# A change to a kernel

A Trainium2 kernel in Tile for eight cores. Each change is traced through the code before it is run; then its result is given, and at the end why.

## The inputs

From the reference program:

~~~python
D_MODEL = 2048
BATCH = 1
SEQ = 128
DEPTH = 1
DEC_BATCH = 1
DEC_SEQ = 512
PAST_LEN = 256
GRID_W = 64
HEAD_DIM = 128
ATTN_WIDTH = D_MODEL // 2
NA_HEADS = ATTN_WIDTH // HEAD_DIM
POOL_WIDTH = D_MODEL - ATTN_WIDTH
POOL_GROUPS = 4
POOL_GROUP_WIDTH = POOL_WIDTH // POOL_GROUPS
POOL_WINDOWS = (2, 4, 8, 16)
MIX_WIDTH = ATTN_WIDTH + POOL_WIDTH
IN_WIDTH = 3 * ATTN_WIDTH + POOL_WIDTH
WIN_R_MAX = 8
WIN_C = 16
STRIP_C = 2 * WIN_C
Q_BLOCK = 128
D_FF = ((8 * D_MODEL + 3 * 256 - 1) // (3 * 256)) * 256
EPS = 1e-6
NEG = -1e30
kernel_name = "hybrid_natten_poolmix_flow_step"
_drawn_inputs = setup_float32
def setup_float32(seed: int = 0) -> dict:
    key = jax.random.key(0)
    ks = jax.random.split(key, 24)
    f32 = jnp.float32
    def nrm(k, shape, scale):
        return jax.random.normal(k, shape, f32) * scale
    def gain(k, shape):
        return 1.0 + 0.05 * jax.random.normal(k, shape, f32)
    return {
        "x_prompt": nrm(ks[0], (BATCH, SEQ, D_MODEL), 1.0),
        "x_sample": nrm(ks[1], (DEC_BATCH, DEC_SEQ, D_MODEL), 1.0),
        "cache_k": nrm(ks[2], (DEC_BATCH, DEPTH, PAST_LEN, NA_HEADS, HEAD_DIM), 1.0),
        "cache_v": nrm(ks[3], (DEC_BATCH, DEPTH, PAST_LEN, NA_HEADS, HEAD_DIM), 1.0),
        "c": nrm(ks[4], (DEC_BATCH, D_MODEL), 1.0),
        "c_ctx": nrm(ks[5], (D_MODEL,), 1.0),
        "w_ada": nrm(ks[6], (DEPTH, D_MODEL, 6 * D_MODEL), 0.5 * D_MODEL ** -0.5),
        "b_ada": nrm(ks[7], (DEPTH, 6 * D_MODEL), 0.02),
        "norm1_g": gain(ks[8], (DEPTH, D_MODEL)),
        "w_in": nrm(ks[9], (DEPTH, D_MODEL, IN_WIDTH), D_MODEL ** -0.5),
        "q_norm_g": gain(ks[10], (DEPTH, HEAD_DIM)),
        "k_norm_g": gain(ks[11], (DEPTH, HEAD_DIM)),
        "rpb": nrm(ks[12], (DEPTH, NA_HEADS, 2 * WIN_R_MAX - 1, 2 * WIN_C - 1), 0.1),
        "w_pool": nrm(ks[13], (DEPTH, POOL_GROUPS, POOL_GROUP_WIDTH, POOL_GROUP_WIDTH), POOL_GROUP_WIDTH ** -0.5),
        "pool_scale": gain(ks[14], (DEPTH, POOL_WIDTH)),
        "out_norm_attn_g": gain(ks[15], (DEPTH, ATTN_WIDTH)),
        "out_norm_pool_g": gain(ks[16], (DEPTH, POOL_WIDTH)),
        "w_out": nrm(ks[17], (DEPTH, MIX_WIDTH, D_MODEL), MIX_WIDTH ** -0.5),
        "norm2_g": gain(ks[18], (DEPTH, D_MODEL)),
        "w_gate": nrm(ks[19], (DEPTH, D_MODEL, D_FF), D_MODEL ** -0.5),
        "w_up": nrm(ks[20], (DEPTH, D_MODEL, D_FF), D_MODEL ** -0.5),
        "w_down": nrm(ks[21], (DEPTH, D_FF, D_MODEL), D_FF ** -0.5),
    }
def setup_float32(seed=0):
    import zlib
    import numpy as np
    out = dict(_drawn_inputs(seed))
    spreads = {}
    factors = {'q_norm_g': 7.568,
     'rpb': 7.637,
     'pool_scale': 5.6,
     'out_norm_attn_g': 5.533,
     'out_norm_pool_g': 5.673,
     'norm2_g': 4.224}
    for name, (base, spread) in spreads.items():
        noise = np.random.default_rng([zlib.crc32(name.encode()), seed]).standard_normal(out[name].shape)
        drawn = base * np.exp(spread * noise) if base else spread * noise
        out[name] = __import__('jax').numpy.asarray(drawn.astype(out[name].dtype))
    for name, factor in factors.items():
        out[name] = (out[name] * factor).astype(out[name].dtype)
    return out
def setup_inputs():
    return {k: jnp.asarray(v).astype(jnp.bfloat16) for k, v in setup_float32(0).items()}
~~~

## The kernel

This version passes the check below. Parts that the changes do not touch are left out, as marked.

~~~python
import numpy as np
import ml_dtypes
import concourse.bass as bass
import concourse.tile as tile
from concourse import mybir
BF = mybir.dt.bfloat16
F32 = mybir.dt.float32
AF = mybir.ActivationFunctionType
OP = mybir.AluOpType
AX = mybir.AxisListType
GROUPS = [list(range(8))]
EIGHT = ("core_a", "core_b", "hbm")
K = 1024
# ... lines 14 to 16 left out
P3 = 90 * K
# ... lines 18 to 20 left out
CHUNKS = ([4, 0, 1], [2, 3])
# ... lines 22 to 56 left out
        rows.append(np.concatenate([s[0], s[1], s[2], s[3], p], axis=1))
# ... lines 58 to 70 left out
def kernel(tc: tile.TileContext, ins: dict, outs: list) -> None:
    nc = tc.nc
    V, S, G, PE, SP = nc.vector, nc.scalar, nc.gpsimd, nc.tensor, nc.sync
# ... lines 74 to 85 left out
    with (
        tc.sbuf_pool(name="arena", bufs=1) as ar,
        tc.sbuf_pool(name="keep", bufs=1) as kp,
        tc.psum_pool(name="psum", bufs=1) as pp,
    ):
        def at(off, shape, dt, name, bufs=1):
            return ar.tile(shape, dt, name=name, tag=name, offset=off, bufs=bufs)
        def small(shape, dt, name, bufs=1):
            return kp.tile(shape, dt, name=name, tag=name, bufs=bufs)
        def ps_big():
            return pp.tile([128, 1024], F32, name="ps_s", tag="s", bufs=2)
        def ps_po():
            return pp.tile([128, 512], F32, name="ps_po", tag="po", bufs=1)
        def ps_fill():
            return pp.tile([128, 512], F32, name="ps_fill", tag="fill", bufs=2)
        def ps_tp(shape=(128, 1024), dt=BF):
            return pp.tile(list(shape), dt, name="ps_tp", tag="tp", bufs=1)
        def gather(dst, src, stream):
            dst, src = dst.bitcast(F32), src.bitcast(F32)
            with tc.collective(replica_groups=GROUPS, shared_outs=[dst], sems=1, stream=stream) as cc:
                inc = cc.remote_dma_broadcast_einops(
# ... lines 107 to 112 stand in the diff
        S.dma_start(vecA[16:32, :], ins["c_ctx"][:].rearrange("(k p) -> k p", p=128))
        cst = small([128, 800], BF, "cst")
        G.dma_start(cst[:], consts[:])
        ident = cst[:, 0:128]
        jrev = cst[:, 128:256]
        mk = cst[0:16, 256:544]
        identf = cst[:, 544:800].bitcast(F32)
        G.dma_start(vecA[32:48, :], ins["norm1_g"][:].rearrange("o (k p) -> (o k) p", p=128))
        pid = nc.partition_id()
        x80 = at(P4, [80, 2048], BF, "x80")
        SP.dma_start(x80[0:64, :], ins["x_sample"][0][bass.ds(pid * 64, 64), :])
        SP.dma_start(x80[64:80, :], ins["x_prompt"][0][bass.ds(pid * 16, 16), :])
# ... lines 125 to 133 left out
        mhalf = small([128, 4], F32, "mhalf")
        V.memset(mhalf[:], -0.5)
        onesf = small([128, 128], F32, "onesf")
# ... lines 137 to 145 stand in the diff
            if j not in ada:
                ada[j] = at(P3, [128, 16, 256], BF, "ada", bufs=4)
            for h in (0, 1) if half is None else (half,):
                it = SP.dma_start(
                    ada[j][:, h * 8:h * 8 + 8, :], wada[:, h * 8:h * 8 + 8, bass.ds(pid * 256 + j * 2048, 256)])
            return it
# ... lines 152 to 155 left out
        vecB = small([12, 128], BF, "vecB")
        vecC = small([7, 128], BF, "vecC")
        G.dma_start(
            vecB[0:12, :],
            ins["b_ada"][:].rearrange("o (j r t p) -> (o j) r t p", j=6, r=8, t=2)[:, bass.ds(pid, 1), :, :],
        )
        G.dma_start(vecC[0:2, :], ins["norm2_g"][:].rearrange("o (t p) -> (o t) p", p=128))
        for i, n in enumerate(["out_norm_attn_g", "pool_scale", "out_norm_pool_g", "q_norm_g", "k_norm_g"]):
            G.dma_start(vecC[2 + i:3 + i, :], ins[n][:])
        winu = ins["w_in"][:].rearrange("o (k p) n -> (o p) k n", p=128)
        w_qkv = at(P2, [128, 16, 384], BF, "w_qkv")
        w_u = at(P2 + 12 * K, [128, 16, 256], BF, "w_u")
        winq = ins["w_in"][:].rearrange("o (k p) (j n) -> (o p) k j n", p=128, j=4)
        def load_qkv(a, b):
            for j in range(3):
                SP.dma_start(w_qkv[:, a:b, j * 128:(j + 1) * 128],
                             winq[:, a:b, j, bass.ds(pid * 128, 128)])
        def gate(ap, src, eng=None):
            s3 = src.unsqueeze(2).to_broadcast(list(ap.shape)) if len(ap.shape) == 3 else src
            (V if eng is None else eng).tensor_copy(ap, s3)
# ... lines 176 to 182 stand in the diff
        V.tensor_scalar(ce[:], cT[:, 0:32], -80.0, None, OP.max)
        S.activation(ce[:], ce[:], AF.Exp, scale=-1.0)
        V.tensor_scalar(ce[:], ce[:], 1.0, None, OP.add)
# ... lines 186 to 193 left out
        xn = at(P4 + 4 * K, [80, 2048], BF, "xn")
        r1 = small([80, 1], F32, "r1")
        S.activation(xn[:], x80[:], AF.Square, scale=2048.0 ** -0.5, accum_out=r1[:])
        rsqrt(r1[:])
        V.tensor_scalar(xn[:], x80[:], r1[:, 0:1], None, OP.mult)
        payA = at(P4 + 10 * K + 768, [128, 16, 48], BF, "payA")
        payB = at(P4 + 9 * K + 512, [128, 514], BF, "payB")
        payBv = payB[:, 0:512].rearrange("p (k f) -> p k f", f=32)
        for half in range(2):
# ... lines 203 to 209 stand in the diff
            S.activation(payA[:, ks, 32:48], tv[:, :, 64:80], AF.Copy)
            V.tensor_copy(payBv[:, ks, :], tv[:, :, 32:64])
        hA = at(P4 + 12 * K + 512, [128, 8, 768], BF, "hA")
        hB = at(P4, [128, 8, 514], BF, "hB")
# ... lines 214 to 221 stand in the diff
        adaS = small([128, 6, 2, 2], F32, "adaS")
        def ada_mm(*js, ps=None, prior=None, pe_prior=None):
            ps = ps_fill() if ps is None else ps
# ... lines 225 to 231 stand in the diff
            a, n = min(js), len(js)
            it = V.tensor_tensor(
# ... lines 234 to 236 left out
            if prior is not None:
                after(it, prior)
        ada_mm(1, 0)
        ev1 = small([128, 8, 8], F32, "ev1")
        gather(ev1[:], adaS[:, 0:2, :, :].rearrange("p j t c -> p (j t c)"), "e1")
        wt = small([128, 128], BF, "junk", bufs=2)
# ... lines 243 to 251 stand in the diff
        psop = small([128, 1], F32, "psop")
        psr = small([128, 1], F32, "psr")
# ... lines 254 to 261 left out
        gate(w_qkv[0:1, 2:16, 0:384:128], adaS[0:1, 0, 0, 0:1])
        for (a, b) in ((2, 4), (4, 8), (8, 12), (12, 16)):
# ... lines 264 to 270 stand in the diff
            if eng is V:
                last["V"] = V.tensor_scalar(dst, src, scl, sft, OP.mult, OP.add)
            else:
                last["S"] = S.activation(dst, src, AF.Identity, scale=scl, bias=sft)
# ... lines 275 to 277 left out
        def hview(t, k):
            return hM[:, k, t * 128:(t + 1) * 128]
        qT = at(P5 + 20 * K, [128, 5, 128], BF, "qT")
        kT = at(P5 + 20 * K + 1280, [128, 5, 128], BF, "kT")
        vt = at(P5 + 20 * K + 2560, [128, 5, 128], BF, "vt")
        PG = [(4,), (0, 1), (2, 3)]
        pay_p = [small([128, 130 * len(g)], BF, "pay_p%d" % i) for i, g in enumerate(PG)]
        pay_kv = small([128, 258], BF, "pay_kv")
        def qkv_post(t, ps):
            junk = small([128, 128], BF, "junk", bufs=2)
            st = small([128, 2], F32, "st", bufs=2)
            i0 = S.activation(junk[:], ps[:, 0:128], AF.Square, scale=128.0 ** -0.5, accum_out=st[:, 0:1])
            after(i0, last["S"])
            S.activation(junk[:], ps[:, 128:256], AF.Square, scale=128.0 ** -0.5, accum_out=st[:, 1:2])
            rsqrt(st[:])
            qk = at(P5 + 24 * K, [128, 256], BF, "qk", bufs=2)
            i1 = V.tensor_tensor(qk[:].rearrange("p (j f) -> p j f", j=2),
                                 ps[:, 0:256].rearrange("p (j f) -> p j f", j=2),
                                 st[:].unsqueeze(2).to_broadcast([128, 2, 128]), OP.mult)
# ... lines 297 to 304 stand in the diff
                V.tensor_tensor(pay_kv[:, 0:128], qk[:, 128:256], kgb[:], OP.mult)
                V.tensor_copy(pay_kv[:, 128:256], vt[:, 4, :])
        pqs = ps_big()
        pq = {4: pqs[:, 0:512], 0: pqs[:, 512:1024], 1: ps_po()}
        for k in range(16):
            modulate(hM[:, k, 512:640].rearrange("p (r c) -> p r c", c=16), hA4[:, :, k, 32:48], k, 1, S)
            modulate_pair(hA4, k, 0, V)
            if k == 14:
# ... lines 313 to 319 stand in the diff
        kgb = small([128, 128], BF, "kgb")
        kg_ap = ins["k_norm_g"][:]
        gate(w_u[0:1, 0:16:8, 0:1], hM[0:1, 15, 0:1])
        for h in range(2):
            SP.dma_start(
# ... lines 325 to 327 left out
        gate(kgb[0:1, 0:1], hM[0:1, 15, 0:1])
        SP.dma_start(kgb[:], bass.AP(kg_ap.tensor, 0, [[0, 128], [1, 128]]))
        ck = at(P5 + 28 * K, [128, 2, 128], BF, "ck")
        gate(ck[0:1, 0, 0:1], hM[0:1, 15, 0:1])
        SP.dma_start(ck[:], ins["cache_k"][:].rearrange("a b (t p) h d -> (a b p) t (h d)", p=128))
        wp = small([128, 2, 128], BF, "wp")
        gate(wp[0:1, 0, 0:1], hM[0:1, 15, 0:1])
        SP.dma_start(wp[:], ins["w_pool"][:].rearrange("a b (t p) e -> (a b p) t e", p=128))
        cv = at(P5 + 28 * K + 512, [128, 2, 128], BF, "cv")
        gate(cv[0:1, 0, 0:1], hM[0:1, 15, 0:1])
# ... lines 338 to 340 left out
        band = at(P5 + 8 * K, [128, 2176], BF, "band")
# ... lines 342 to 344 left out
        wg = at(0, [128, 16, 704], BF, "wg")
# ... lines 346 to 353 left out
        def load_late():
            row_store(0, 2)
            order = [last["row"]]
            for t in (4, 0, 1):
                if t == 4:
                    order.append(SP.dma_start(xs[:, t, :], ins["x_prompt"][0][:, bass.ds(pid * 256, 256)]))
                else:
                    order.append(load_xs(t))
            order.append(row_load(0))
            for a, b in zip(order, order[1:]):
                after(b, a)
        def load_xs(t):
            return SP.dma_start(xs[:, t, :], xs_view[:, t * 16:(t + 1) * 16, bass.ds(pid * 256, 256)])
        pqB = ps_big()
        pq2 = {2: pqB[:, 0:512], 3: pqB[:, 512:1024]}
        for t in (4, 0, 1):
            qkv_post(t, pq[t])
        wuT = at(P4, [128, 2, 2048], BF, "wuT")
        w_c = at(P4 + 10 * K + 512, [128, 16, 128], BF, "w_c")
        def wu_T(g, k0):
# ... lines 374 to 380 stand in the diff
            src = tp[:].rearrange("p (c f) -> p c f", c=2)
            if g % 2 == 0:
                V.tensor_copy(wuT[:, :, 512 * g:512 * g + 512], src)
            else:
                S.activation(wuT[:, :, 512 * g:512 * g + 512], src, AF.Copy)
            return it
        def make_wc(g):
            ps = ps_fill()
# ... lines 389 to 395 stand in the diff
                S.activation(dst, ps[:], AF.Copy)
            else:
# ... lines 398 to 404 stand in the diff
            if k in (7, 9, 12, 14):
                last["T", k + 1] = wu_T((7, 9, 12, 14).index(k), k)
# ... lines 407 to 413 stand in the diff
        wu = at(22 * K, [128, 16, 704], BF, "wu")
        usrc = ins["w_up"][:].rearrange("o (k p) n -> (o p) k n", p=128)
        def load_gu(a, b, src=None, which=(0, 1)):
            for (w, d) in [((wg, gsrc), (wu, usrc))[i] for i in which]:
                if src is not None:
                    gate(w[0:1, 0, a:a + src.shape[-1]], src)
                SP.dma_start(w[:, :, a:b], d[:, :, a:b])
        rowg = small([128, 2, 2, 256], F32, "rowg")
        def row_store(gi, j):
            for c in range(2):
                last["row"] = SP.dma_start(row_d[gi][c:c + 1, :].rearrange("o (t p) -> (o p) t", p=128), adaS[:, j, :, c])
        def row_load(gi):
            return SP.dma_start(rowg[:, gi, :, :].rearrange("p c f -> p (c f)"),
# ... lines 427 to 434 left out
        def attention(t):
            for _ in attention_steps(t):
                pass
        def attention_steps(t, order=()):
            order = dict(order)
            def step(n, inst):
                if n in order:
                    after(inst, last[order[n]])
# ... lines 443 to 469 stand in the diff
            nm = small([128, 2], F32, "nm", bufs=2)
            it = V.tensor_reduce(nm[:, 0:1], ps[:, 0:n], AX.X, OP.max, negate=True)
            if t in (2, 3):
                after(it, last["vseq"])
            p = at(P5 + 15 * K, [128, 640], BF, "p", bufs=2)
            S.activation(p[:, 0:n], ps[:, 0:n], AF.Exp, bias=nm[:, 0:1], accum_out=nm[:, 1:2])
            yield
            it = V.reciprocal(nm[:, 1:2], nm[:, 1:2])
            if t in (2, 3):
                after(it, last["vseq"])
            V.tensor_scalar(p[:, 0:n], p[:, 0:n], nm[:, 1:2], None, OP.mult)
# ... lines 481 to 487 stand in the diff
            V.tensor_copy(pT[:, 0:n], tp[:, 0:n])
            yield
            po = ps_po()
            for i in range(nt):
                if i * 128 < nloc:
# ... lines 493 to 499 stand in the diff
            ch = 0 if t in CHUNKS[0] else 1
            i = CHUNKS[ch].index(t)
            pay = pay_a1 if ch else pay_a[t]
            po_ = i * 128 if ch else 0
            S.activation(pay[:, po_:po_ + 128], po[:, 0:128], AF.Copy, scale=vb[:, 14:15])
            sq = small([128, 128], BF, "sq", bufs=2)
# ... lines 506 to 512 stand in the diff
        evp = [at(P4, [128, 8, 130], BF, "evp0"), at(P4 + 2080, [128, 8, 260], BF, "evp1"),
               at(P4 + 6240, [128, 8, 260], BF, "evp2")]
        y0 = at(P5 + 12 * K + 512, [128, 5, 128], BF, "y0")
# ... lines 516 to 522 stand in the diff
        NEIGH = {0: (0, 1, 3), 1: (0, 1, 2), 2: (1, 3, 2), 3: (0, 3, 2)}
        sqp = at(P5 + 25 * K, [128, 640], BF, "sqp")
        def pool(g):
            toks = PG[g]
            n = len(toks) * 128
            ps = ps_fill() if g else ps_big()
# ... lines 529 to 538 stand in the diff
            S.activation(sqp[:, o:o + n], ps[:, 0:n], AF.Square, scale=psr[:, 0:1])
            V.tensor_scalar(pay[:, 0:n], ps[:, 0:n], psop[:, 0:1], None, OP.mult)
            yield
            if g == 0:
                pst, c0 = ps, 512
            else:
                if g == 1:
# ... lines 546 to 552 stand in the diff
            yield
        attention(4)
# ... lines 555 to 566 left out
        next(pl[0])
        y_tile(1)
        next(pl[0])
        y_tile(3)
        y_tile(2)
        next(pl[1])
        next(pl[2])
        next(pl[1])
        next(pl[2])
# ... lines 576 to 582 stand in the diff
        def vseq(inst):
            if "vseq" in last:
                after(inst, last["vseq"])
            last["vseq"] = inst
        def rms(ev, name, late=False):
            n = ev.shape[1]
            rr = small([128, 3], F32, name, bufs=3)
            vseq(V.tensor_reduce(rr[:, 0:n], ev, AX.X, OP.add))
            rsqrt(rr[:, 0:n], late=late)
            return rr
        def rank_sums(ev):
# ... lines 594 to 602 stand in the diff
                                        OP.mult, OP.mult))
            vseq(V.tensor_tensor(x1[:, t, :], ta[:], xs[:, t, :], OP.add))
        def pool_tile(ch, i, rP):
            return pool_tile_b(ch, i, *pool_tile_a(ch, i, rP))
        def pool_tile_a(ch, i, rP):
# ... lines 608 to 616 stand in the diff
            x1b = small([128, 256], BF, "x1b", bufs=2)
            vseq(V.tensor_tensor(x1b[:], tb[:], x1[:, t, :], OP.add))
            return tb, x1b
        def pool_tile_b(ch, i, tb, x1b):
            t = CHUNKS[ch][i]
# ... lines 622 to 628 stand in the diff
            S.activation(pay3[t][:, 0:128], tp[:, 0:128], AF.Copy, scale=s2[:, 0, cnd:cnd + 1])
            S.activation(pay3[t][:, 129:257], tp[:, 128:256], AF.Copy, scale=s2[:, 1, cnd:cnd + 1])
            gather(ev3[ch][:, i], pay3[t][:], "e3%d" % t)
            return t, tb
# ... lines 633 to 641 stand in the diff
        SP.dma_start(wg[:, 8:16, 0:256], gsrc[:, 8:16, 0:256])
# ... lines 643 to 648 stand in the diff
        attn_tile(0, 0, rA4[:, 0:1])
        tile4 = pool_tile_a(0, 0, rP4[:, 0:1])
        rA0 = rms_att0(1, 3)
        ada_mm(4, 3, prior=last["vseq"], pe_prior=last["pm", 4])
# ... lines 653 to 655 left out
        for t in (1, 2, 3):
            V.memset(pay3[t][:, 128:258:129], 0.0)
        for t, cnd in ((4, 1), (0, 0)):
# ... lines 659 to 688 stand in the diff
            rA1 = rms(rank_sums(eva[1][:, :, 256:260]), "rA", late=True)
# ... lines 690 to 696 stand in the diff
            SP.dma_start(outs[2][0, 0].rearrange("t h d -> t (h d)"), ev_kv[:, :, 0:128])
            SP.dma_start(outs[3][0, 0].rearrange("t h d -> t (h d)"), ev_kv[:, :, 128:256])
            dsrc = ins["w_down"][:].rearrange("o (r f) n -> (o r) f n", r=8)
            gate(wd[0:1, :, 0:6:5, 0:1].rearrange("p r t n -> p r (t n)"), pay3[3][0:1, 258:260].bitcast(F32))
            for r in range(8):
                SP.dma_start(wd[:, r, 0:5, :], dsrc[r, 0:640, :].rearrange("(t p) n -> p t n", p=128))
# ... lines 703 to 708 stand in the diff
            [at(P4, [128, 8, 3, 256], BF, "arB0"), at(P4 + 12 * K + 256, [128, 8, 3, 256], BF, "arB1")],
        ]
# ... lines 711 to 716 stand in the diff
            W = nt * w1
            r2 = small([128, 3], F32, "r2", bufs=2)
            red = V.tensor_reduce(
                r2[:, 0:nt], ev3[ch][:, :, :, 258:260].bitcast(F32).rearrange("p i r o -> p i (r o)"),
                AX.X, OP.add)
            if ch == 1:
                tc.add_manual_dep(red.ins, mark.ins.name, mybir.DependencyInfo(
                    mybir.DependencyClass.NoSync, mybir.DependencyReason.DATA), reason="engine order")
            rsqrt(r2[:, 0:nt], late=ch == 1)
            rb = None
# ... lines 727 to 733 stand in the diff
                            wh = at(44 * K, [128, 16, 128], BF, "wh")
# ... lines 735 to 741 stand in the diff
                        gp, up = ps[0:64, 0:512], ps[64:128, 0:512]
# ... lines 743 to 759 stand in the diff
                    if ch == 0:
                        V.tensor_copy(bgu[0:m, ft, 0, :], gp[:, 128:258:129])
                        V.tensor_copy(bgu[0:m, ft, 1, :], up[:, 128:258:129])
                    g1 = at(P3 + 24 * K, [128, 384], F32, "g1", bufs=2)
                    u1 = at(P3 + 27 * K, [128, 384], F32, "u1", bufs=2)
                    sg = at(P3 + 30 * K, [128, 384], BF, "sg", bufs=2)
                    for (d1, src, rr) in ((g1, gp, rb[0:m, 0:n]), (u1, up, rbu[:, 0:n])):
# ... lines 767 to 769 left out
                    spans = ((0, 128, 0), (128, 384, 1)) if ch == 0 else ((0, 256, 1),)
                    for (a, b, cnd) in spans:
                        sa = S.activation(sg[0:m, a:b], g1[0:m, a:b], AF.Silu, bias=bgu[0:m, ft, 0, cnd:cnd + 1])
                        stt = V.scalar_tensor_tensor(
# ... lines 774 to 784 stand in the diff
                        mark = stt
                        ada_mm(5)
                        row_store(1, 5)
                        row_load(1)
                    if ch == 0 and ft == 2:
                        mark0 = (stt, sa)
                dst = arv[ch][grp]
                gather(dst[:].rearrange("p r t f -> p r (t f)"),
                       aw[ch][:, 3 * grp:3 * grp + 3, :].rearrange("p t f -> p (t f)"), "e4%d%d" % (ch, grp))
        nt_last = len(CHUNKS[1]) - 1
        ys_view = outs[1][0].rearrange("(r c) d -> r c d", c=64)
        for ch, toks in enumerate(CHUNKS):
            for i, t in enumerate(toks):
                cnd = 1 if t == 4 else 0
                final = ch == 1 and i == nt_last
                halves = ((0, 128), (128, 256)) if final else ((0, 256),)
                if not final:
                    fo = small([128, 256], BF, "fo", bufs=2)
                fin = at((ch * 3 + i) * 4 * K, [128, 8, 256], BF, "fin%d" % t)
# ... lines 804 to 807 left out
                for hi, (a, b) in enumerate(halves):
                    pd = ps_po() if (i + hi) % 2 == 0 else ps_fill()
                    pd2 = ps_big()
                    w = b - a
# ... lines 812 to 818 stand in the diff
                    tz = small([128, 256], F32, "ta", bufs=2)
                    V.tensor_tensor(tz[:, a:b], pd2[:, 0:w], rowg[:, 1, cnd, a:b], OP.mult)
# ... lines 821 to 827 stand in the diff
                    if final:
                        foh, finh = small([128, 256], BF, "fo", bufs=2)[:, 0:128], fin[:, :, a:b]
                    else:
                        foh, finh = fo[:], fin[:]
                    V.tensor_tensor(foh, ty[:, a:b], x1[:, t, a:b], OP.add)
                    gather(finh, foh, "e5%d%d" % (t, hi))
                SP.dma_start(dst3, fin[:])
~~~

## The check

Each version is built for the chip and then run in the instruction-level simulator with its race detector on. The run must end, and the outputs must be finite and agree with the reference within bounds. A version can fail by a data race, a semaphore race, a deadlock, NaN or inf, wrong values, a read of memory that it has not written, or a refusal by the build. The simulator fills memory that was never written with NaN and refuses most reads of bytes that still belong to an earlier tile. Tile gives a tile its slot at its first write; tiles of one tag take their slots in the order in which the code first writes them, while other ready work may be reordered; a deadlock over slots is found when the kernel is built.

## Change 1, to the kernel above

~~~diff
--- before.py
+++ after.py
@@ -107,6 +107,19 @@
                     dst, src, remote_sem=cc.sems[0], repeat="R p f -> S p R f")
                 cc.wait_inc(cc.sems[0], inc, acquire=[dst])
                 return cc.last_trigger
+        last = {}
+        def after(inst, prior):
+            tc.add_manual_dep(inst.ins, prior.ins.name, mybir.DependencyInfo(
+                mybir.DependencyClass.NoSync, mybir.DependencyReason.DATA), reason="engine order")
+        def chain(it):
+            if last.get("chain"):
+                after(it, last["pe"])
+            last["pe"] = it
+            return it
+        def mm(*a, **kw):
+            return chain(PE.matmul(*a, **kw))
+        def tr(*a):
+            return chain(PE.transpose(*a))
         S.preload_act_table_set("natural_log_exp_and_others")
         vecA = small([48, 128], BF, "vecA")
         S.dma_start(vecA[0:16, :], ins["c"][:].rearrange("o (k p) -> (o k) p", p=128))
@@ -137,9 +150,6 @@
         V.memset(onesf[:], 1.0)
         ones1 = small([128, 1], BF, "ones1")
         V.memset(ones1[:], 1.0)
-        def after(inst, prior):
-            tc.add_manual_dep(inst.ins, prior.ins.name, mybir.DependencyInfo(
-                mybir.DependencyClass.NoSync, mybir.DependencyReason.DATA), reason="engine order")
         wada = ins["w_ada"][:].rearrange("o (k p) n -> (o p) k n", p=128)
         ada = {}
         def load_ada(j, half=None):
@@ -176,7 +186,7 @@
         load_qkv(0, 2)
         SP.dma_start(rp[:, 16:16 + 465], ins["rpb"][:].rearrange("o h a b -> (o h) (a b)"))
         ptA = ps_tp((128, 48))
-        PE.transpose(ptA[:, 0:32], vecA[0:32, :], cst[0:32, 0:32])
+        tr(ptA[:, 0:32], vecA[0:32, :], cst[0:32, 0:32])
         cT = small([128, 48], F32, "cT")
         V.tensor_copy(cT[:, 0:32], ptA[:, 0:32])
         ce = small([128, 32], F32, "ce")
@@ -203,7 +213,7 @@
             tp = ps_tp() if half == 0 else pp.tile([128, 1024], BF, name="ps_fb", tag="fill", bufs=2)
             for kk in range(8):
                 k = half * 8 + kk
-                PE.transpose(tp[:, kk * 80:(kk + 1) * 80], xn[:, k * 128:(k + 1) * 128], cst[0:80, 0:80])
+                tr(tp[:, kk * 80:(kk + 1) * 80], xn[:, k * 128:(k + 1) * 128], cst[0:80, 0:80])
             tv = tp[:, 0:640].rearrange("p (k f) -> p k f", f=80)
             ks = slice(half * 8, half * 8 + 8)
             V.tensor_copy(payA[:, ks, 0:32], tv[:, :, 0:32])
@@ -214,8 +224,8 @@
         hM = at(PH, [128, 16, 640], BF, "hM")
         gather(hA[:], payA[:].rearrange("p k f -> p (k f)"), "xA")
         ptB = ps_tp((128, 64))
-        PE.transpose(ptB[:, 0:12], vecB[:], cst[0:12, 0:12])
-        PE.transpose(ptB[:, 16:64], vecA[:], cst[0:48, 0:48])
+        tr(ptB[:, 0:12], vecB[:], cst[0:12, 0:12])
+        tr(ptB[:, 16:64], vecA[:], cst[0:48, 0:48])
         vb = small([128, 19], F32, "vb")
         V.tensor_copy(vb[:, 0:12], ptB[:, 0:12])
         V.tensor_copy(cT[:, 32:48], ptB[:, 48:64])
@@ -225,7 +235,7 @@
             for j in js:
                 for t in range(2):
                     for k in range(16):
-                        it = PE.matmul(ps[:, 4 * j + 2 * t:4 * j + 2 * t + 2], lhsT=ada[j][:, k, t * 128:(t + 1) * 128],
+                        it = mm(ps[:, 4 * j + 2 * t:4 * j + 2 * t + 2], lhsT=ada[j][:, k, t * 128:(t + 1) * 128],
                                        rhs=sc[:, k, :], start=k == 0, stop=k == 15)
                         if pe_prior is not None:
                             after(it, pe_prior)
@@ -243,9 +253,9 @@
         V.tensor_scalar(wt[:], ident, adaS[:, 0, 0, 0:1], None, OP.mult)
         warm = ps_po()
         for i in range(6):
-            PE.matmul(warm[:], lhsT=wt[:], rhs=cst[:, 0:512], start=True, stop=True)
+            mm(warm[:], lhsT=wt[:], rhs=cst[:, 0:512], start=True, stop=True)
         ptC = ps_tp((128, 8))
-        PE.transpose(ptC[:, 0:7], vecC[:], cst[0:7, 0:7])
+        tr(ptC[:, 0:7], vecC[:], cst[0:7, 0:7])
         V.tensor_copy(vb[:, 12:19], ptC[:, 0:7])
         qs = small([128, 1], F32, "qs")
         V.scalar_tensor_tensor(qs[:], vb[:, 17:18], 128.0 ** -0.5, vb[:, 18:19], OP.mult, OP.mult)
@@ -264,7 +274,6 @@
             load_qkv(a, b)
         hA4 = hA[:].rearrange("p r (k f) -> p r k f", f=48)
         hB4 = hB[:, :, 0:512].rearrange("p r (k f) -> p r k f", f=32)
-        last = {}
         def modulate(dst, src, k, cnd, eng):
             scl = s1[:, cnd, k:k + 1]
             sft = ev1[:, k // 2, (k % 2) * 2 + cnd:(k % 2) * 2 + cnd + 1]
@@ -297,8 +306,8 @@
             after(i1, last["V"])
             S.activation(vt[:, t, :], ps[:, 256:384], AF.Copy)
             tp = ps_tp()
-            PE.transpose(tp[:, 0:128], qk[:, 0:128], ident)
-            PE.transpose(tp[:, 128:256], qk[:, 128:256], ident)
+            tr(tp[:, 0:128], qk[:, 0:128], ident)
+            tr(tp[:, 128:256], qk[:, 128:256], ident)
             V.tensor_copy(qT[:, t, :], tp[:, 0:128])
             V.tensor_scalar(kT[:, t, :], tp[:, 128:256], qs[:, 0:1], None, OP.mult)
             if t == 4:
@@ -313,7 +322,7 @@
                 V.tensor_copy(payB[:, 512:514], hM[:, 14, 0:2])
                 gather(hB[:], payB[:], "xB")
             for t in (4, 0, 1):
-                PE.matmul(pq[t][:, 0:384], lhsT=hview(t, k), rhs=w_qkv[:, k, :], start=k == 0, stop=k == 15)
+                mm(pq[t][:, 0:384], lhsT=hview(t, k), rhs=w_qkv[:, k, :], start=k == 0, stop=k == 15)
         for k in range(16):
             modulate_pair(hB4, k, 2, V if k % 3 < 2 else S)
         chunk = at(P5 + 27 * K, [128, 265], BF, "chunk")
@@ -374,7 +383,7 @@
             tp = pp.tile([128, 1024], BF, name="ps_fb", tag="fill", bufs=2)
             for c in range(2):
                 for kk in range(4):
-                    it = PE.transpose(tp[:, (c * 4 + kk) * 128:(c * 4 + kk + 1) * 128],
+                    it = tr(tp[:, (c * 4 + kk) * 128:(c * 4 + kk + 1) * 128],
                                       w_u[:, 4 * g + kk, c * 128:(c + 1) * 128], ident)
                     if c == 0 and kk == 0:
                         after(it, last["PE", k0])
@@ -389,7 +398,7 @@
             for kk in range(4):
                 k = 4 * g + kk
                 for c in range(2):
-                    PE.matmul(ps[:, kk * 128:(kk + 1) * 128], lhsT=wuT[:, c, k * 128:(k + 1) * 128],
+                    mm(ps[:, kk * 128:(kk + 1) * 128], lhsT=wuT[:, c, k * 128:(k + 1) * 128],
                               rhs=wp[:, c, :], start=c == 0, stop=c == 1)
             dst = w_c[:, 4 * g:4 * g + 4, :].rearrange("p k f -> p (k f)")
             if g % 2 == 0:
@@ -398,7 +407,7 @@
                 V.tensor_copy(dst, ps[:])
         for k in range(16):
             for t in (2, 3):
-                it = PE.matmul(pq2[t][:, 0:384], lhsT=hview(t, k), rhs=w_qkv[:, k, :], start=k == 0, stop=k == 15)
+                it = mm(pq2[t][:, 0:384], lhsT=hview(t, k), rhs=w_qkv[:, k, :], start=k == 0, stop=k == 15)
                 if ("T", k) in last and t == 2:
                     after(it, last["T", k])
                 last["PE", k] = it
@@ -407,7 +416,7 @@
         ckT = at(P5 + 29 * K, [128, 256], BF, "ckT")
         tpc = ps_tp()
         for i in range(2):
-            PE.transpose(tpc[:, i * 128:(i + 1) * 128], ck[:, i, :], ident)
+            tr(tpc[:, i * 128:(i + 1) * 128], ck[:, i, :], ident)
         V.tensor_scalar(ckT[:], tpc[:, 0:256], vb[:, 17:18], 128.0 ** -0.5, OP.mult, OP.mult)
         for t in (2, 3):
             qkv_post(t, pq2[t])
@@ -443,27 +452,27 @@
             ps = ps_big()
             if t == 4:
                 nloc, n = 128, 128
-                PE.matmul(ps[:, 0:128], lhsT=qT[:, 4, :], rhs=kT[:, 4, :], start=True, stop=True)
+                mm(ps[:, 0:128], lhsT=qT[:, 4, :], rhs=kT[:, 4, :], start=True, stop=True)
             else:
                 kts = KEYT[t]
                 nk = len(kts)
                 nloc = nk * 128
                 n = nloc + 256
-                first = PE.matmul(ps[:, 0:nloc], lhsT=qT[:, t, :],
+                first = mm(ps[:, 0:nloc], lhsT=qT[:, t, :],
                                   rhs=kT[:, kts[0]:kts[0] + nk, :], start=True, stop=False)
                 step(0, first)
                 b0 = 16 + (kts[0] - t) * 16
                 c3 = chunk[:]
                 bias_ap = bass.AP(c3.tensor, c3.offset + b0, [list(c3.ap[0]), [16, nk], [31, 8], [1, 16]])
-                PE.matmul(ps[:, 0:nloc], lhsT=jrev, rhs=bias_ap, start=False, stop=False)
+                mm(ps[:, 0:nloc], lhsT=jrev, rhs=bias_ap, start=False, stop=False)
                 m3 = mk
                 mask_ap = bass.AP(m3.tensor, m3.offset + moff[t], [list(m3.ap[0]), [16, nk], [0, 8], [1, 16]])
-                PE.matmul(ps[:, 0:nloc], lhsT=mk[:, 0:128], rhs=mask_ap, start=False, stop=True)
+                mm(ps[:, 0:nloc], lhsT=mk[:, 0:128], rhs=mask_ap, start=False, stop=True)
                 if nk == 2:
-                    PE.matmul(ps[:, nloc:nloc + 256], lhsT=qT[:, t, :], rhs=ckT[:], start=True, stop=True)
+                    mm(ps[:, nloc:nloc + 256], lhsT=qT[:, t, :], rhs=ckT[:], start=True, stop=True)
                 else:
                     for i in range(2):
-                        PE.matmul(ps[:, nloc + i * 128:nloc + (i + 1) * 128], lhsT=qT[:, t, :],
+                        mm(ps[:, nloc + i * 128:nloc + (i + 1) * 128], lhsT=qT[:, t, :],
                                   rhs=ckT[:, i * 128:(i + 1) * 128], start=True, stop=True)
             if t in (2, 3):
                 yield
@@ -481,7 +490,7 @@
             tp = ps_tp()
             nt = n // 128
             for i in range(nt):
-                it = PE.transpose(tp[:, i * 128:(i + 1) * 128], p[:, i * 128:(i + 1) * 128], ident)
+                it = tr(tp[:, i * 128:(i + 1) * 128], p[:, i * 128:(i + 1) * 128], ident)
                 if i == 0:
                     step(1, it)
             pT = at(P5 + 17 * K + 512, [128, 640], BF, "pT", bufs=2)
@@ -493,7 +502,7 @@
                     vv = vt[:, 4 if t == 4 else KEYT[t][i], :]
                 else:
                     vv = cv[:, i - nloc // 128, :]
-                it = PE.matmul(po[:, 0:128], lhsT=vv, rhs=pT[:, i * 128:(i + 1) * 128],
+                it = mm(po[:, 0:128], lhsT=vv, rhs=pT[:, i * 128:(i + 1) * 128],
                                start=i == 0, stop=i == nt - 1)
                 if i == 0:
                     step(2, it)
@@ -506,7 +515,7 @@
             S.activation(sq[:], po[:, 0:128], AF.Square, scale=1.0 / 32)
             yield
             pst = po[:, 256:512]
-            step(3, PE.matmul(pst[:, 0:1], lhsT=sq[:], rhs=ones1[:], start=True, stop=True))
+            step(3, mm(pst[:, 0:1], lhsT=sq[:], rhs=ones1[:], start=True, stop=True))
             so = 256 + 2 * i if ch else 128
             V.tensor_copy(pay[:, so:so + 2].bitcast(F32), pst[:, 0:1])
         eva = [at(P4 + 14 * K + 512, [128, 3, 8, 130], BF, "eva0"), at(P4 + 20 * K + 768, [128, 8, 260], BF, "eva1")]
@@ -516,7 +525,7 @@
         def y_tile(t):
             ps = ps_fill()
             for k in range(16):
-                last["y"] = PE.matmul(ps[:, 0:128], lhsT=hview(t, k), rhs=w_c[:, k, :], start=k == 0, stop=k == 15)
+                last["y"] = mm(ps[:, 0:128], lhsT=hview(t, k), rhs=w_c[:, k, :], start=k == 0, stop=k == 15)
             S.activation(y0[:, t, :], ps[:, 0:128], AF.Copy)
         def send_att(t):
             gather(eva[0][:, CHUNKS[0].index(t)], pay_a[t][:], "e2a%d" % t)
@@ -529,10 +538,10 @@
             for i, t in enumerate(toks):
                 dst = ps[:, i * 128:(i + 1) * 128]
                 if t == 4:
-                    PE.matmul(dst, lhsT=y0[:, 4, :], rhs=band[:, 2048:2176], start=True, stop=True)
+                    mm(dst, lhsT=y0[:, 4, :], rhs=band[:, 2048:2176], start=True, stop=True)
                 else:
                     for j, s in enumerate(NEIGH[t]):
-                        last["pool"] = PE.matmul(dst, lhsT=y0[:, s, :], rhs=band[:, s * 512 + t * 128:s * 512 + (t + 1) * 128],
+                        last["pool"] = mm(dst, lhsT=y0[:, s, :], rhs=band[:, s * 512 + t * 128:s * 512 + (t + 1) * 128],
                                   start=j == 0, stop=j == 2)
             pay = pay_p[g]
             o = (0, 128, 384)[g]
@@ -546,7 +555,7 @@
                     last["pst"] = ps_po()
                 pst, c0 = last["pst"], 2 * g
             for i in range(len(toks)):
-                PE.matmul(pst[:, c0 + i:c0 + 1 + i], lhsT=sqp[:, o + i * 128:o + (i + 1) * 128], rhs=ones1[:],
+                mm(pst[:, c0 + i:c0 + 1 + i], lhsT=sqp[:, o + i * 128:o + (i + 1) * 128], rhs=ones1[:],
                           start=True, stop=True)
             V.tensor_copy(pay[:, n:n + 2 * len(toks)].bitcast(F32), pst[:, c0:c0 + len(toks)])
             gather(evp[g][:], pay[:], "e2p%d" % g)
@@ -576,7 +585,7 @@
         def warm_pe(lhsT, n):
             w = ps_fill()
             for i in range(n):
-                PE.matmul(w[:], lhsT=lhsT, rhs=cst[:, 0:512], start=True, stop=True)
+                mm(w[:], lhsT=lhsT, rhs=cst[:, 0:512], start=True, stop=True)
         x1 = small([128, 5, 256], F32, "x1")
         pay3 = {t: small([128, 260], BF, "pay3_%d" % t) for t in (4, 0, 1, 2, 3)}
         ev3 = [at(P2, [128, 3, 8, 260], BF, "ev3a"), at(P2 + 12 * K + 512, [128, 2, 8, 260], BF, "ev3b")]
@@ -594,9 +603,9 @@
             return ev.bitcast(F32).rearrange("p r t -> p t r")
         def attn_tile(ch, i, rA):
             t = CHUNKS[ch][i]
-            ps = ps_fill()
+            ps = ps_big() if t == 4 else ps_fill()
             for r in range(8):
-                last["am", t] = PE.matmul(ps[:, 0:256], lhsT=eva[0][:, i, r, 0:128] if ch == 0 else eva[1][:, r, i * 128:(i + 1) * 128],
+                last["am", t] = mm(ps[:, 0:256], lhsT=eva[0][:, i, r, 0:128] if ch == 0 else eva[1][:, r, i * 128:(i + 1) * 128],
                                           rhs=w_out[:, r, :], start=r == 0, stop=r == 7)
             ta = small([128, 256], F32, "ta", bufs=2)
             vseq(V.scalar_tensor_tensor(ta[:], ps[:, 0:256], rA, rowg[:, 0, int(t == 4), :],
@@ -608,9 +617,9 @@
             t = CHUNKS[ch][i]
             cnd = int(t == 4)
             g, j = {4: (0, 0), 0: (1, 0), 1: (1, 1), 2: (2, 0), 3: (2, 1)}[t]
-            ps = ps_big() if t in (4, 0) else ps_fill()
+            ps = ps_big() if t == 0 else ps_fill()
             for r in range(8):
-                last["pm", t] = PE.matmul(ps[:, 0:256], lhsT=evp[g][:, r, j * 128:(j + 1) * 128],
+                last["pm", t] = mm(ps[:, 0:256], lhsT=evp[g][:, r, j * 128:(j + 1) * 128],
                                           rhs=w_out[:, 8 + r, :], start=r == 0, stop=r == 7)
             tb = at(P4 + 10 * K + 512, [128, 256], F32, "tb", bufs=3)
             vseq(V.scalar_tensor_tensor(tb[:], ps[:, 0:256], rP, rowg[:, 0, cnd, :], OP.mult, OP.mult))
@@ -622,7 +631,7 @@
             cnd = int(t == 4)
             tp = ps_tp()
             for dt_ in range(2):
-                PE.transpose(tp[:, dt_ * 128:(dt_ + 1) * 128], x1b[:, dt_ * 128:(dt_ + 1) * 128], ident)
+                tr(tp[:, dt_ * 128:(dt_ + 1) * 128], x1b[:, dt_ * 128:(dt_ + 1) * 128], ident)
             junk2 = small([128, 256], BF, "junk2", bufs=2)
             S.activation(junk2[:], x1b[:], AF.Square, scale=2048.0 ** -0.5,
                          accum_out=pay3[t][:, 258:260].bitcast(F32))
@@ -633,9 +642,7 @@
         def add_pool(pairs):
             for t, tb in pairs:
                 after(V.tensor_tensor(x1[:, t, :], tb[:], x1[:, t, :], OP.add), last["vseq"])
-        att2, att3 = (
-            attention_steps(2, {0: "pool", 1: ("am", 1), 2: ("g", 4, 0), 3: ("g", 4, 1)}),
-            attention_steps(3, {0: ("pm", 1), 1: ("g", 0, 0), 2: ("g", 0, 1), 3: ("g", 1, 1)}))
+        att2, att3 = attention_steps(2), attention_steps(3)
         def rms_att0(a, b):
             return rms(eva[0][:, a:b, :, 128:130].bitcast(F32).rearrange("p t r o -> p t (r o)"), "rA")
         gate(wg[0:1, 8, 0:1], pay_p[2][0:1, 258:259])
@@ -643,6 +650,7 @@
         gate(xs[0:1, 2:4, 0:1], pay_p[2][0:1, 258:260])
         load_xs(2)
         load_xs(3)
+        last["chain"] = True
         next(att2)
         rA4 = rms_att0(0, 1)
         rP4 = rms(rank_sums(evp[0][:, :, 128:130]), "rP")
@@ -659,30 +667,39 @@
             V.tensor_copy(pay3[t][:, 128:258:129], adaS[:, 3, :, cnd])
         done = [pool_tile_b(0, 0, *tile4)]
         attn_tile(0, 1, rA0[:, 0:1])
+        gate(wu[0:1, 0, 0:1], x1[0:1, 0, 0:1])
+        SP.dma_start(wu[:, 0:8, 0:256], usrc[:, 0:8, 0:256])
         rP0 = rms(rank_sums(evp[1][:, :, 256:260]), "rP")
-        next(att2)
-        done.append(pool_tile(0, 1, rP0[:, 0:1]))
+        tile0 = pool_tile_a(0, 1, rP0[:, 0:1])
         attn_tile(0, 2, rA0[:, 1:2])
+        done.append(pool_tile_b(0, 1, *tile0))
         tile1 = pool_tile_a(0, 2, rP0[:, 1:2])
+        next(att3)
+        ps01 = [ps_fill(), ps_fill()]
+        def gate_mm(i, ft):
+            for k in range(16):
+                mm(ps01[ft][:, i * 129:(i + 1) * 129], lhsT=wg[:, k, ft * 128:(ft + 1) * 128],
+                   rhs=ev3[0][:, i, k // 2, (k % 2) * 129:(k % 2) * 129 + 129],
+                   start=k == 0, stop=k == 15)
+        gate_mm(0, 0)
         done.append(pool_tile_b(0, 2, *tile1))
         next(att2)
+        gate(wu[0:1, 8, 0:2], pay3[1][0:1, 255:257])
+        SP.dma_start(wu[:, 8:16, 0:256], usrc[:, 8:16, 0:256])
+        load_gu(256, 704, pay3[1][0:1, 255:257])
+        gate_mm(0, 1)
+        next(att2)
+        add_pool(done)
+        gate_mm(1, 0)
+        next(att2)
         next(att3)
+        gate_mm(1, 1)
         next(att3)
-        load_gu(0, 256, pay3[1][0:1, 255:257], which=(1,))
-        load_gu(256, 704, pay3[1][0:1, 255:257])
-        add_pool(done)
-        ps01 = [ps_big(), ps_big()]
-        for i, t in enumerate(CHUNKS[0]):
-            for ft in range(2):
-                for k in range(16):
-                    last["g", t, ft] = PE.matmul(
-                        ps01[ft][:, i * 129:(i + 1) * 129], lhsT=wg[:, k, ft * 128:(ft + 1) * 128],
-                        rhs=ev3[0][:, i, k // 2, (k % 2) * 129:(k % 2) * 129 + 129],
-                        start=k == 0, stop=k == 15)
-                for a, n in {(4, 0): ((att2, 1),), (4, 1): ((att2, 1),), (0, 0): ((att3, 1),),
-                             (0, 1): ((att3, 1),), (1, 1): ((att3, 1),)}.get((t, ft), ()):
-                    for _ in range(n):
-                        next(a, None)
+        next(att2, None)
+        gate_mm(2, 0)
+        next(att3)
+        gate_mm(2, 1)
+        next(att3, None)
         gather(eva[1][:], pay_a1[:], "e2b")
         wd = at(P3, [128, 8, 6, 256], BF, "wd")
         def second_chunk():
@@ -690,7 +707,10 @@
             rP1 = rms(rank_sums(evp[2][:, :, 256:260]), "rP", late=True)
             for i in range(2):
                 attn_tile(1, i, rA1[:, i:i + 1])
-            add_pool([pool_tile(1, i, rP1[:, i:i + 1]) for i in range(2)])
+            yield
+            parts = [pool_tile_a(1, i, rP1[:, i:i + 1]) for i in range(2)]
+            yield
+            add_pool([pool_tile_b(1, i, *parts[i]) for i in range(2)])
             ev_kv = at(P4 + 20 * K, [128, 8, 258], BF, "ev_kv")
             V.tensor_copy(pay_kv[:, 256:258], pay3[3][:, 0:2])
             gather(ev_kv[:], pay_kv[:], "ekv")
@@ -703,6 +723,8 @@
             for h in range(2):
                 SP.dma_start(wd[64 * h:64 * h + 64, h:8:2, 5, :],
                              dsrc[h:8:2, 640:704, :].rearrange("r p n -> p r n"))
+            yield
+        second = second_chunk()
         aw = [at(P5 + 19 * K, [128, 6, 384], BF, "awA"), at(P5 + 24 * K, [128, 6, 256], BF, "awB")]
         arv = [
             [at(PH, [128, 8, 3, 384], BF, "arA0"), at(P5, [128, 8, 3, 384], BF, "arA1")],
@@ -711,6 +733,7 @@
         bgu = small([128, 6, 2, 2], F32, "bgu")
         FT = ([0, 1, 2], [3, 4, 5])
         for ch, toks in enumerate(CHUNKS):
+            last["chain"] = ch == 0
             nt = len(toks)
             n = nt * 128
             w1 = 129 if ch == 0 else 128
@@ -727,7 +750,7 @@
             for grp in range(2):
                 for slot, ft in enumerate(FT[grp]):
                     early = ch == 0 and ft < 2
-                    ps = ps01[ft] if early else ps_big()
+                    ps = ps_big()
                     m = 64 if ft == 5 else 128
                     if ft == 5:
                         if ch == 0:
@@ -735,7 +758,7 @@
                             after(V.tensor_copy(wh[:, :, 0:64], wg[:, :, 640:704]), mark0[0])
                             after(S.activation(wh[:, :, 64:128], wu[:, :, 640:704], AF.Copy), mark0[1])
                         for k in range(16):
-                            last["gu", 5] = PE.matmul(
+                            last["gu", 5] = mm(
                                       ps[:, 0:W], lhsT=wh[:, k, :],
                                       rhs=ev3[ch][:, :, k // 2, (k % 2) * 129:(k % 2) * 129 + w1],
                                       start=k == 0, stop=k == 15)
@@ -743,17 +766,19 @@
                     else:
                         for (wt, o2) in ((wg, 0), (wu, 512))[int(early):]:
                             for k in range(16):
-                                last["gu", ft] = PE.matmul(
+                                last["gu", ft] = mm(
                                     ps[:, o2:o2 + W], lhsT=wt[:, k, ft * 128:(ft + 1) * 128],
                                     rhs=ev3[ch][:, :, k // 2, (k % 2) * 129:(k % 2) * 129 + w1],
                                     start=k == 0, stop=k == 15)
-                        gp, up = ps[:, 0:512], ps[:, 512:1024]
+                            if ch == 0 and o2 == 0 and ft in (2, 3):
+                                next(second)
+                        gp, up = (ps01[ft] if early else ps)[:, 0:512], ps[:, 512:1024]
                     if rb is None:
-                        pr = ps_fill()
+                        pr = ps_po()
                         for i in range(nt):
                             dg = small([128, 128], F32, "dg", bufs=3)
                             V.tensor_scalar(dg[:], identf[:], r2[:, i:i + 1], None, OP.mult)
-                            PE.matmul(pr[:, i * 128:(i + 1) * 128], lhsT=onesf[:], rhs=dg[:], start=True, stop=True)
+                            mm(pr[:, i * 128:(i + 1) * 128], lhsT=onesf[:], rhs=dg[:], start=True, stop=True)
                         rb = at(P5 + 27 * K, [128, 384], F32, "rb", bufs=2)
                         S.activation(rb[:, 0:n], pr[:, 0:n], AF.Copy)
                     rbu = rb[64:128, :] if ft == 5 else rb
@@ -774,11 +799,11 @@
                             aw[ch][0:m, ft, a:b],
                             u1[0:m, a:b], bgu[0:m, ft, 1, cnd:cnd + 1], sg[0:m, a:b], OP.add, OP.mult)
                     if ch == 0 and ft == 0:
-                        ada[5] = at(P3, [128, 16, 256], BF, "ada", bufs=4)
+                        ada[5] = at(P3 + 8 * K, [128, 16, 256], BF, "ada5")
                         gate(ada[5][0:1, 0:16:8, 0], aw[0][0:1, 0, 382:384])
                         load_ada(5)
                     if ch == 0 and ft == 2:
-                        second_chunk()
+                        next(second)
                     if ft == 5:
                         V.tensor_copy(aw[ch][64:128, 5, 0:n], aw[ch][0:64, 5, 0:n])
                     if ch == 0 and ft == 4:
@@ -812,7 +837,7 @@
                     tok = slice(i * 128, (i + 1) * 128)
                     for r in range(8):
                         h = r % 2
-                        it = PE.matmul((pd, pd2)[h][:, 0:w], lhsT=arv[ch][1][64 * h:64 * h + 64, r, 2, tok],
+                        it = mm((pd, pd2)[h][:, 0:w], lhsT=arv[ch][1][64 * h:64 * h + 64, r, 2, tok],
                                        rhs=wd[64 * h:64 * h + 64, r, 5, a:b], start=r < 2, stop=h == 1 and r == 7)
                         if ch == 0 and r == 0:
                             after(it, last["gu", 5])
@@ -821,7 +846,7 @@
                     V.tensor_tensor(x1[:, t, a:b], x1[:, t, a:b], tz[:, a:b], OP.add)
                     for ft in range(5):
                         for r in range(8):
-                            PE.matmul(pd[:, 0:w], lhsT=arv[ch][ft // 3][:, r, ft % 3, tok],
+                            mm(pd[:, 0:w], lhsT=arv[ch][ft // 3][:, r, ft % 3, tok],
                                       rhs=wd[:, r, ft, a:b], start=False, stop=ft == 4 and r == 7)
                     ty = small([128, 256], F32, "ta", bufs=2)
                     V.tensor_tensor(ty[:, a:b], pd[:, 0:b - a], rowg[:, 1, cnd, a:b], OP.mult)
~~~

### Trace

1. Hunks in order.
 - `last`, `after` are defined earlier; `chain`, `mm`, `tr` wrap PE calls.
 - Most hunks swap `PE.matmul`/`PE.transpose` for the wrappers with the same operands.
 - `attn_tile` takes `ps_big` for t=4, and `pool_tile_a` takes it only for t=0 (tags "s", "fill").
 - The `order` dicts of att2 and att3 go, and `last["chain"] = True` appears.
 - The first-chunk sequence is rewritten: `wu` loads in halves, `ps01` moves to two "fill" banks, `gate_mm` is new.
 - `second_chunk` becomes a generator.
 - `early` tiles take gate values from `ps01` and up values from a new `ps_big`.
 - `pr` moves from "fill" to "po".
 - `ada[5]` becomes its own tile "ada5" at `P3 + 8 * K`.

2. Can a wrapper meet a missing name? `last = {}` now precedes the first `tr` (ptA), and the second `last = {}` is removed, so no key is lost. `chain` reads `last["pe"]` only when the flag is set, and each earlier call stored it. `tr(*a)` receives three positionals everywhere. Both wrappers return the instruction, which `after`, `step` and `last[...]` need. No fault here.

3. Do the generators still reach their ends? An attention generator for t=2 or 3 yields after the scores, after Exp, after pT and after Square, so the fifth `next` ends it. For att2, the calls are before `rA4`, after `pool_tile_b(0, 2, ...)`, after `gate_mm(0, 1)`, after `gate_mm(1, 0)`, and `next(att2, None)`: five. For att3, they are before `ps01`, after `gate_mm(1, 0)`, after `gate_mm(1, 1)`, after `gate_mm(2, 0)`, and the last with `None`: five. The old printed calls also made five each, so the unseen lines near `ada_mm(4, 3...)` add none. The old order keys are gone with their dicts, and `dict(())` is empty. `last["vseq"]` exists before the second `next(att2)` because `rms` sets it.

4. `second` has three yields. It is advanced at ft=2 after the gate half, at the end of ft=2, and at ft=3 after the gate half. These are three `next` calls, and none raises StopIteration. All its code runs in ch 0, before ch 1 reads `ev3[1]`.

5. Tag "s" (two slots) from chain start. att2 writes first (tile A) and holds its slot until its Exp in the second `next(att2)`. `attn_tile(0, 0)` takes B, read by one vector op. Then `pool_tile_a(0, 1)` takes C, and att3's scores take D, both while A is still held. The second `next(att2)` is written after D.
 Question: can C get a slot? B is released by the `ta` operation, which precedes C in code and needs nothing later. C takes that slot; C is read by the `tb` operation, and D follows in the same slot.
 If slots rotated strictly, C would need A. A's reduction carries `after(it, last["vseq"])`, an edge behind C's own reader, and that would be a cycle. The scheduler is described as allocating from a pool of free slots, not by rotation, so C uses B's slot. This remains the sharpest dependence on the allocator.

6. Continuing "s": A goes at att2's Exp and D at att3's Exp, both before the chunk loop. ft=0 and ft=1 then take one `ps_big` each, released by their `u1`/`bgu` reads. ft=2 and ft=3 hold a tile across `next(second)`. Inside that generator t is 2 or 3, so `attn_tile` and `pool_tile_a` use "fill" and no further "s" slot is needed.

7. Tag "fill" (two slots). `pool_tile_a(0, 0)`, `ada_mm(4, 3)`, `attn_tile(0, 1)`, `attn_tile(0, 2)` and `pool_tile_a(0, 2)` each have readers written beside them. Then `ps01[0]` is first written in `gate_mm(0, 0)` and `ps01[1]` in `gate_mm(0, 1)`, and both slots stay full until ft=0 and ft=1 read `gp`. Does anything printed between them want "fill"? Attention uses s, tp and po; `pool_tile_b` uses tp; `pr` now uses po. Nothing does. The next "fill" is `attn_tile(1, 0)` at ft=2, after both gp reads are written. Those reads need `rb`, whose `pr` matmuls come earlier in the PE chain. No cycle arises.

8. att2 fills po at its fourth step and last copies from it at its fifth, before att3's fourth step. `pr` follows att3's fifth. For ch 1, `pr` precedes every `pd` in code and depends on nothing from them. tp is written by `pool_tile_b` 0, 1, 2, then att2, then att3, each followed by its own copy.

9. Accumulation in `ps01`. Each bank holds columns 0..386 of 512. Groups in bank 0 run i=0, 1, 2, each k=0..15 complete before the next group's start. The Trainium skill's PSUM page says a starting matmul clears the bank's written bits but not its data; no group is open at that time, so finished columns survive. The chain fixes this order. Columns 128 and 257, read by `bgu`, come from i=0 and i=1 as the layout wants.

10. Is an operand of `gate_mm` late? i=0 needs gather e34, issued in `pool_tile_b(0, 0)`; i=1 needs e30; i=2 needs e31 from `pool_tile_b(0, 2)`, written before `gate_mm(2, 0)` with its transposes ahead in the chain. The PE waits, but every producer precedes it. `wg[:, 0:8, 0:256]` is loaded in lines left out, and the diff removes only the `wu` load of that span.

11. `wu` columns 0:256: rows 0:8 are gated on `x1[0:1, 0, 0:1]`, written by `attn_tile(0, 1)` immediately above. Rows 8:16 are gated on `pay3[1][0:1, 255:257]`, inside the `129:257` activation. Both gates are 2-D with equal shapes. Columns 256:704 follow through `load_gu`, so all 16 by 704 are covered. The first write is earlier than before; older tiles read in the gap include evp, eva, w_out and xs. The first two sit in P4, and the last two are still read by `second_chunk` after `wu` fills in the old order.

12. "ada5" occupies P3+8K to P3+16K, inside `wd` (P3 to P3+24K). `wd` is gated at ft=3, while `ada_mm(5)` reads at ft=4. Which tile is first? The ada5 gate needs aw of ft=0; the `wd` gate needs `pay3[3]`, whose transposes sit in the chain behind ft=3's gate matmuls. ada5 is also earlier in code. `wd` then waits for `ada_mm(5)`, whose matmuls depend on no `wd` byte; `wd` is first read in the final stage. Older ada tiles are finished by `ada_mm(4, 3)`.

13. Small tags: `tb` has three slots, held by t=4, 0, 1 until `add_pool(done)`, then two for t=2, 3. `x1b` has two slots, and in `parts` exactly two are live. These fit.

14. Forecast: no certain fault stands. Tracked dependencies close the races, and the sums are unchanged. The riskiest new access is C's first write, while A is held; its closing line is the `vseq(V.scalar_tensor_tensor(ta[:], ps[:, 0:256]...` read that frees B, given free-pool allocation. The residual danger is a build-time deadlock over slots. A pass is expected.

Verdict before the run: it passes the check (chance of passing: 80 in 100).

### Result

The version passed the check.

## Why change 1 passed

A near version deadlocked:

~~~text
concourse.bass_interp.DeadlockException: Deadlock detected!
Tile g1_1396 (needed by I-1399, InstTensorTensor from kernel.py::792) is waiting for a slot of tag 'g1' (without tag= or offset=, a tile's tag is its name) of pool 'arena' (bufs=2); live tiles on the bytes of that tag's free slots: ada_1373.
Tile u1_1397 (needed by I-1400, InstTensorTensor from kernel.py::792) is waiting for a slot of tag 'u1' (without tag= or offset=, a tile's tag is its name) of pool 'arena' (bufs=2); live tiles on the bytes of that tag's free slots: ada_1373.
[cut]
~~~

From that version to this one:

~~~diff
--- before.py
+++ after.py
@@ -800,5 +800,5 @@
                             u1[0:m, a:b], bgu[0:m, ft, 1, cnd:cnd + 1], sg[0:m, a:b], OP.add, OP.mult)
                     if ch == 0 and ft == 0:
-                        ada[5] = at(P3, [128, 16, 256], BF, "ada", bufs=4)
+                        ada[5] = at(P3 + 8 * K, [128, 16, 256], BF, "ada5")
                         gate(ada[5][0:1, 0:16:8, 0], aw[0][0:1, 0, 382:384])
                         load_ada(5)
~~~

The change broke most easily where `ada[5]` is placed. An ada tile is 16*256*2 = 8192 bytes, so four buffers from `P3` fill `P3` to `P3 + 32 * K`. The fourth spans `P3 + 24 * K` to `P3 + 32 * K`, and `g1`, `u1` and `sg` lie inside it.

The near version differs only in keeping `ada[5] = at(P3, ..., "ada", bufs=4)`. Its message shows `ada_1373` live on the free slots of `g1` and `u1`. So the tile had received that fourth slot.

It is released only after `ada_mm(5)` at `ft == 4`. With `last["chain"] = ch == 0`, those matmuls stand behind the gate and up matmuls of ft=3 and ft=4. ft=1 and ft=2 hold both "s" slots. ft=1's holds only the up half, and it is not freed before the read that writes `u1`, so ft=3's `ps_big()` waits, and the ring closes. The message names the two waits; the chain half is read from the code.

`at(P3 + 8 * K, ..., "ada5")` covers `P3 + 8 * K` to `P3 + 16 * K`, clear of them. It meets `wd` (`P3` to `P3 + 24 * K`), but `wd` only waits for `ada_mm(5)`, which reads nothing of it.

The old kernel had the same placement; likely its unchained `ada_mm(5)` could run early (not run).

The trace in hindsight. The forecast was right, but the trace left the deciding place half checked. Step 12 gives one false reason: the `wd` gate reads only `pay3[3][0:1, 258:260]`, which the Square in `pool_tile_b` writes from `x1b`, so it does not wait for the transposes; in the chain it waits for the matmuls of `pool_tile_a(1, 1)`, which stand behind ft=2's up matmuls and ahead of ft=3's gate matmuls. The conclusions of the other steps hold. Step 12 also came nearest to the cause: it placed `ada5` correctly, compared it only with `wd` and older ada tiles, and never asked why the tile had to leave the four-buffer tag, whose last slot lies under `g1`, `u1` and `sg`. Step 14 named tile C in tag "s" as riskiest instead. The recount agrees: five calls per attention generator, three for `second`, columns 0..386. Steps 3, 10 and 11 rested partly on left-out lines; step 5 rested on free-pool allocation. The pass settles that C found a slot and that the build met no slot cycle; it settles nothing about a chip.

To carry over. When a change chains one engine's instructions in program order, check each tile that a late chained instruction releases: list every tag whose bytes overlap any slot it could get, and see whether work earlier in the chain needs those bytes.
